# A change to a kernel

A Trainium2 kernel in Tile. Each change is traced through the code before it is run; then its result is given, and at the end why.

## The inputs

From the reference program:

~~~python
D_MODEL = 1024
BATCH = 1
SEQ = 256
DEPTH = 2
N_MIXERS = 2
N_RET_LAYERS = (DEPTH + 1) // 2
N_MLA_LAYERS = DEPTH // 2
DN_ALPHA = (2.0 * DEPTH) ** 0.25
DN_BETA = (8.0 * DEPTH) ** -0.25
LN_EPS = 1e-5
ROPE_BASE = 10000.0
RET_HEADS = 4
RET_DK = D_MODEL // RET_HEADS
RET_DV = 2 * RET_DK
RET_HK = RET_HEADS * RET_DK
RET_HV = RET_HEADS * RET_DV
RET_IN = 2 * RET_HK + 2 * RET_HV
RET_CHUNK = 128
MLA_HEADS = 8
MLA_NOPE = 128
MLA_ROPE = 64
MLA_VDIM = 128
MLA_Q_RANK = 384
MLA_KV_RANK = 256
MLA_IN = MLA_Q_RANK + MLA_KV_RANK + MLA_ROPE
MLA_QBLOCK = 128
PEER_HEADS = 8
PEER_NKEYS = 128
PEER_EXPERTS = PEER_NKEYS * PEER_NKEYS
PEER_DKEY = 256
PEER_HALF = PEER_DKEY // 2
PEER_TOPK = 16
PEER_TOKEN_BLOCK = 128
DEPTH_2 = 1
CHUNK = 64
QBLK = 128
MEM_LEN = 256
EPS = 1e-6
POOL_WIDTH = D_MODEL // 4
POOL_GROUPS = 4
POOL_GDIM = POOL_WIDTH // POOL_GROUPS
POOL_WINDOWS = (2, 4, 8, 16)
RWKV_WIDTH = D_MODEL // 4
RWKV_HEAD = 64
RWKV_HEADS = RWKV_WIDTH // RWKV_HEAD
def setup_inputs(seed=0):
    out = dict(first_inputs(seed))
    for name, value in second_inputs(seed + 1).items():
        if name != "x":
            out[name + "_2"] = value
    return out
def setup_inputs(seed=0):
    import zlib
    import numpy as np
    out = dict(_drawn_inputs(seed))
    spreads = {}
    factors = {'ret_gn_g': 8.0,
     'ret_gn_b': 7.889,
     'mla_q_norm': 8.0,
     'mla_kv_norm': 8.0,
     'mix_norm_g_2': 2.836,
     'pool_scale_2': 7.436,
     'rwkv_w2_2': 7.55,
     'rwkv_a0_2': 5.796,
     'rwkv_k_k_2': 6.921,
     'rwkv_k_a_2': 4.163,
     'rwkv_ln_w_2': 8.0,
     'rwkv_ln_b_2': 8.0,
     'diff_q_norm_2': 6.175,
     'diff_k_norm_2': 6.185,
     'diff_lk1_2': 4.37,
     'diff_lk2_2': 4.976,
     'diff_subln_2': 5.862,
     'xa_norm_g_2': 8.0,
     'mem_norm_g_2': 8.0,
     'xa_q_norm_2': 8.0,
     'xa_k_norm_2': 8.0,
     'ffn_norm_g_2': 12.47,
     'ffn_conv_b_2': 17.614}
    for name, (base, spread) in spreads.items():
        noise = np.random.default_rng([zlib.crc32(name.encode()), seed]).standard_normal(out[name].shape)
        drawn = base * np.exp(spread * noise) if base else spread * noise
        out[name] = __import__('jax').numpy.asarray(drawn.astype(out[name].dtype))
    for name, factor in factors.items():
        out[name] = (out[name] * factor).astype(out[name].dtype)
    return out
~~~

## The kernel

This version passes the check below. Parts that the changes do not touch are left out, as marked.

~~~python
import math
from contextlib import ExitStack
import concourse.bass as bass
import concourse.tile as tile
from concourse import mybir
from concourse._compat import with_exitstack
F32 = mybir.dt.float32
F32R = mybir.dt.float32r
F16 = mybir.dt.float16
I32 = mybir.dt.int32
U32 = mybir.dt.uint32
AF = mybir.ActivationFunctionType
OP = mybir.AluOpType
AX = mybir.AxisListType
PSUM = bass.MemoryType.PSUM
ALPHA = 4.0 ** 0.25
LN_EPS = 1e-5
RMS_EPS = 1e-6
GN_EPS = 64e-5
NEG = -3.0e38
VCOLS = [
    ("gn_g", 16), ("gn_b", 16), ("mla_q", 3), ("mla_kv", 2), ("pool_s", 2),
# ... lines 23 to 30 left out
NV = _o
NLATER = 1
FILL = 30, 8, 10
TAIL = 3
MEM0 = 50
G0, GR, TK = 36, 2.5, 34
GS = 32768.0
class Parts:
    def __init__(self, parts):
        self.parts = parts
    def __getitem__(self, k):
        return self.parts[k // 4][:, k % 4]
    def two(self, k):
        return self.parts[k // 4][:, k % 4:k % 4 + 2]
class Fill:
    def __init__(self, K, h, tiles, loads, splits):
        self.K, self.h, self.tiles = K, h, tiles
        self.at = {}
        for i, k in enumerate(loads):
            self.at.setdefault(k, []).append((self.load, i))
        for a, k in enumerate(splits):
            self.at.setdefault(k, []).append((self.split, a))
        self.X = None
    def before(self, k):
        for f, i in self.at.get(k, ()):
            f(i)
    def load(self, i):
        if self.X is None:
            self.X, self.W = self.tiles()
        self.K.nc.sync.dma_start(self.X[:, 2 * i:2 * i + 2].bitcast(F32), self.K.md[:, i])
    def split(self, a):
        K = self.K
        raw = K.rawp.tile([128, 1024], F32, name="raw")
        K.nc.sync.dma_start(raw, K.I["xa_wk"][2 * self.h + a])
        K.split(self.W[:, 2 * a], self.W[:, 2 * a + 1], raw)
    def products(self):
        nc = self.K.nc
        self.p = self.K.mm("mk").rearrange("p (a b) -> p a b", a=2)
        for a in range(2):
            for j, (w, x) in enumerate(((0, 0), (1, 0), (0, 1))):
                for k in range(8):
                    yield nc.tensor.matmul(self.p[:, a, :], self.W[:, 2 * a + w, k * 128:(k + 1) * 128], self.X[:, k, x],
                                           start=k == 0 and j == 0, stop=k == 7 and j == 2)
    def part(self, n, first):
        if n == FILL[0]:
            self.todo = self.products()
        for i in range(n):
            ins = next(self.todo)
            if i == 0:
                self.K.after(ins, first)
        return ins
# ... lines 82 to 90 left out
        def owed():
            ss = K.big("xss")
            for tb in range(2):
                for a in range(2):
                    nc.tensor.matmul(ss[:, tb:tb + 1], sq[:, a, tb * 128:(tb + 1) * 128], K.ones[:, 0:1], start=a == 0, stop=a == 1)
            r = K.small(4, "kr")
            nc.vector.tensor_scalar(r[:, 2:4], ss[:, 0:2], 1.0 / 256, RMS_EPS, op0=OP.mult, op1=OP.add)
            K.power(r[:, 0:2], r[:, 2:4], 2)
            r = K.row_scale(r)
            nc.vector.tensor_mul(k, k, r[:, None, :].to_broadcast([128, 2, 256]))
            nc.sync.dma_start(K.kd[:, h], k.rearrange("p a b -> p (a b)"))
        K.owed = owed
class Kern:
    def __init__(self, ctx, tc, I, out, stop=None, dbg=None):
        self.tc, self.nc, self.I, self.out = tc, tc.nc, I, out
        self.stop, self.dbg = stop, dbg
        pool = lambda name, bufs, **kw: ctx.enter_context(tc.tile_pool(name=name, bufs=bufs, **kw))
        self.cp = pool("const", 1)
        self.pctx = None
        self.gate = self.pgate = self.tgate = self.later = None
        self.turned = []
        self.rawp = pool("rawp", 3)
        self.hip = pool("hip", TAIL + 1)
        self.lop = pool("lop", TAIL + 1)
        self.xp = pool("xp", 2)
        self.tmp = pool("tmp", 2)
        self.st = pool("st", 4)
        self.pm = pool("pm", 2, space=PSUM)
        self.hs = tc.dram_tile([128, 2, 1024], F32, name="hs")
        self.md = tc.dram_tile([128, 4, 2, 2, 256], F32, name="md")
        self.kd = tc.dram_tile([128, 4, 512], F32, name="kd")
        self.owed = None
    def phase(self, kind):
# ... lines 124 to 126 left out
        pool = lambda name, bufs, **kw: self.pctx.enter_context(self.tc.tile_pool(name=name, bufs=bufs, **kw))
        if kind:
            self.kind = kind
            self.pages = pool("pages", 8 if kind == "pages" else 1)
            if kind != "pages":
                self.actx = ExitStack()
                self.pctx.push(self.actx)
                self.first_arena = self.actx.enter_context(self.tc.tile_pool(name="arena", bufs=1))
            self.ps = pool("ps", 1, space=PSUM)
    def page(self, name):
        return self.pages.tile([128, 4096], F32, name=name, tag="pg")
    def arena(self, name, first=False):
        return (self.first_arena if first else self.pages).tile([128, 16384], F32, name=name, tag="ar")
    def acc(self, name="acc"):
        return self.ps.tile([128, 512], F32, name=name, tag="acc", bufs=4)
    def mm(self, name="mm"):
        return self.pm.tile([128, 512], F32, name=name, tag="mm")
    def big(self, name="big"):
        if self.kind == "pages":
            return self.ps.tile([128, 512], F32, name=name, tag="g", bufs=2)
        return self.ps.tile([128, 1024], F32, name=name, tag="g", bufs=3)
    def t2(self, name="t2"):
        return self.tmp.tile([128, 512], F32, name=name, tag="t2", bufs=2)
    def small(self, n, name="sm"):
        return self.st.tile([128, 32], F32, name=name, tag="sm", bufs=8)[:, :n]
    def v(self, name, j=0):
        o = VOFF[name] + j
        return self.vec[:, o:o + 1]
    def split(self, hi, lo, src):
        return self.nc.scalar.activation(hi, src, AF.Copy), self.nc.vector.tensor_sub(lo, src, hi.bitcast(F32))
    def ws(self, src, w, inner=None):
        if self.first is not None:
            raw, self.first = self.first, None
        else:
            raw = self.rawp.tile([128, 1024], F32, name="raw")[:, :w]
            self.nc.sync.dma_start(raw if inner is None else raw.rearrange("p (a b) -> p a b", b=inner), src)
        hi = self.hip.tile([128, 1024], F32R, name="hi")[:, :w]
        lo = self.lop.tile([128, 1024], F32R, name="lo")[:, :w]
        ins = self.split(hi, lo, raw)
        if self.gate is not None:
            gate, n = self.gate
            if n > 0:
                for i in ins:
                    self.after(i, gate)
            self.gate = (gate, n + 1) if n < 5 else None
            if n == NLATER and self.later is not None:
                self.flush(ins[1])
        return hi, lo
    def gemm_f(self, out, hi, lo, xh, xl, nk, m=128):
        for j, (l, r) in enumerate(((hi, xh), (lo, xh), (hi, xl))):
            for k in range(nk):
                ins = self.nc.tensor.matmul(out, l[:, k * m:(k + 1) * m], r[k], start=k == 0 and j == 0, stop=k == nk - 1 and j == 2)
                if self.pgate is not None:
                    self.after(ins, self.pgate)
                    self.pgate = None
    def gemm_t(self, accs, hi, lo, xh, xl, k, first, last, n=512):
        for tb in range(2):
            a, b = xh[k][:, tb * 128:(tb + 1) * 128], xl[k][:, tb * 128:(tb + 1) * 128]
            for j, (l, r) in enumerate(((a, hi), (a, lo), (b, hi))):
                for c, o in enumerate(accs[tb]):
                    ins = self.nc.tensor.matmul(o, l, r[:, c * n:(c + 1) * n], start=first and j == 0, stop=last and j == 2)
        return ins
    def rows_gemm(self, accs, nk, w, x, done=None, late=0, fill=None):
        tail = []
        for k in range(nk):
            if fill is not None:
                fill.before(k)
            hi, lo = self.ws(w(k), 1024)
            if k < nk - TAIL:
                ins = self.gemm_t(accs, hi, lo, *x(k), k == 0, False)
                if k == late:
                    self.late = ins
            else:
                tail.append((hi, lo, x(k)))
        ins = None
        for tb in range(2):
            ts = slice(tb * 128, (tb + 1) * 128)
            for c, o in enumerate(accs[tb]):
                for i, (hi, lo, (xh, xl, k)) in enumerate(tail):
                    for j, (l, r) in enumerate(((xh, hi), (xh, lo), (xl, hi))):
                        last, ins = ins, self.nc.tensor.matmul(o, l[k][:, ts], r[:, c * 512:(c + 1) * 512], start=nk <= TAIL and i == 0 and j == 0,
                                                               stop=i == len(tail) - 1 and j == 2)
                        if last is not None:
                            self.after(ins, last)
            if fill is not None and tb == 1:
                self.turned, self.tgate = [], fill.part(FILL[0], ins)
            if done is not None:
                done(tb)
        if fill is not None:
            fill.rest()
    def accs(self):
        if self.kind != "pages":
            return [[self.mm("acc") for _ in range(2)], [self.big("acc")[:, :512] for _ in range(2)]]
        return [[self.acc() for _ in range(2)] for _ in range(2)]
    def transpose(self, out, in_):
        return self.nc.tensor.transpose(out, in_, self.ident)
    def xt(self):
        q = [self.x4() for _ in range(2)]
        return tuple(Parts([x[i] for x in q]) for i in range(2))
    def htile(self):
        return self.xp.tile([128, 2, 1024], F32, name="h", tag="h", bufs=1)
    def spill(self):
        def f(ins):
            if later is not None:
                later(ins)
            self.nc.sync.dma_start(self.hs, self.h)
            self.h = None
        later, self.later = self.later, f
        if later is None:
            self.flush(None)
    def flush(self, ins):
        later, self.later = self.later, None
        later(ins)
    def x4(self):
        xh = self.xp.tile([128, 4, 256], F32R, name="xh")
        xl = self.xp.tile([128, 4, 256], F32R, name="xl")
        return xh, xl
    def turn(self, src, X, tb, c):
        p = self.tp(c)
        for a in range(4):
            self.pgate = self.transpose(p[:, a], src[:, a * 128:(a + 1) * 128])
            if self.tgate is not None:
                self.after(self.pgate, self.tgate)
                self.tgate = None
        self.turned.append(self.pgate)
        self.put(p, X, tb, c)
    def tp(self, c):
        p = self.acc("tp") if self.kind == "pages" else self.mm("tp") if c else self.big("tp")[:, :512]
        return p.rearrange("p (a b) -> p a b", a=4)
    def put(self, p, X, tb, c):
        hi, lo = (x.parts[c][:, :, tb * 128:(tb + 1) * 128] for x in X)
        ins = self.split(hi, lo, p)[1]
        self.gate = ins, 0
        return ins
    def after(self, ins, first):
        self.tc.add_manual_dep(ins.ins, first.ins.name, mybir.DependencyInfo(mybir.DependencyClass.NoSync, mybir.DependencyReason.SCHED_ONLY),
                               reason="buffer in use")
    def power(self, out, in_, n):
        self.nc.gpsimd.tensor_tensor(out, in_, self.mhalf[:, :n], op=OP.pow)
    def row(self, dst, src, i, n, late=False):
        ld = self.nc.sync.dma_start(dst, bass.AP(tensor=src.tensor, offset=src.offset + i * 1024, ap=[[0, 128], [1024, n], [1, 1024]]))
        if late:
            self.after(ld, self.late)
    def row_norm(self, tb, y):
        nc, rn = self.nc, self.rn
        s = self.small(1, "ss")
        nc.scalar.activation(y[:, tb], self.h[:, tb], AF.Square, accum_out=s)
        nc.vector.tensor_scalar(rn[:, tb:tb + 1], s, 1.0 / 1024, RMS_EPS, op0=OP.mult, op1=OP.add)
        self.power(rn[:, 2 + tb:3 + tb], rn[:, tb:tb + 1], 1)
    def row_scale(self, r):
        nc = self.nc
        p = self.big("rb")[:, :256]
        for tb in range(2):
            R = self.t1("R")[:, :128]
            nc.vector.tensor_scalar(R, self.ones, r[:, tb:tb + 1], None, op0=OP.mult)
            nc.tensor.matmul(p[:, tb * 128:(tb + 1) * 128], R, self.ident, start=True, stop=True)
        return p
    def layer_norm(self, accs, i, page, rms=None):
        nc = self.nc
        st = self.st.tile([128, 2, 2, 6], F32, name="bst", bufs=2)
        mv = self.st.tile([128, 2, 2], F32, name="bmv", bufs=2)
        rs = self.small(6, "rs").rearrange("p (a b) -> p a b", a=2)
        cs = [slice(c * 512, (c + 1) * 512) for c in range(2)]
        S = {}
        lows = []
        def start():
# ... lines 293 to 306 left out
            X = self.xh, self.xl = self.xt()
# ... lines 308 to 342 left out
            def later(first):
                a = nc.vector.tensor_mul(y[:, 0], y[:, 0], gb[:, 0])
                if first is not None:
                    self.after(a, first)
                nc.vector.tensor_add(h[:, 0], y[:, 0], gb[:, 1])
                if rms is not None:
                    self.row_norm(0, y)
                    nc.vector.scalar_tensor_tensor(y[:, 1], y[:, 1], m, gb[:, 0], op0=OP.subtract, op1=OP.mult)
                    nc.vector.scalar_tensor_tensor(h[:, 1], y[:, 1], rs[:, 1, 1:2], gb[:, 1], op0=OP.mult, op1=OP.add)
                    self.row_norm(1, y)
            self.later = later
        return done
    def rms_turn(self, src, y, g, X, tb):
        nc = self.nc
        s = self.small(5, "rms")
        cs = [slice(c * 512, (c + 1) * 512) for c in range(2)]
        for c, o in enumerate(cs):
            nc.scalar.activation(y[:, tb, o], src[:, tb, o], AF.Square, accum_out=s[:, c:c + 1])
        nc.vector.tensor_add(s[:, 2:3], s[:, 0:1], s[:, 1:2])
        nc.vector.tensor_scalar(s[:, 3:4], s[:, 2:3], 1.0 / 1024, RMS_EPS, op0=OP.mult, op1=OP.add)
        self.power(s[:, 4:5], s[:, 3:4], 1)
        for c, o in enumerate(cs):
            nc.vector.scalar_tensor_tensor(y[:, tb, o], src[:, tb, o], s[:, 4:5], g[:, o], op0=OP.mult, op1=OP.mult)
            self.turn(y[:, tb, o], X, tb, c)
    def add_turn(self, accs, i):
        nc = self.nc
        S = {}
# ... lines 370 to 387 left out
    def dump(self, name, ap):
        if self.dbg is not None and name in self.dbg:
            if self.later is not None:
                self.flush(None)
            self.nc.sync.dma_start(self.dbg[name], ap)
    def pay(self):
        if self.owed is not None:
            owed, self.owed = self.owed, None
            owed()
    def setup(self):
        nc, cp, I = self.nc, self.cp, self.I
        eps = cp.tile([128, 14], F32, name="eps")
        nc.vector.memset(eps[:, 0:1], LN_EPS)
        nc.scalar.activation(eps[:, 2:3], eps[:, 0:1], AF.Copy)
        self.first = self.rawp.tile([128, 1024], F32, name="raw")
# ... lines 403 to 406 left out
        self.xh, self.xl = self.xt()
# ... lines 408 to 413 left out
        self.vec = cp.tile([128, NV], F32, name="vec")
# ... lines 415 to 418 left out
        self.ident = cp.tile([128, 128], F32, name="ident")
        nc.vector.tensor_scalar(self.ident, jp, 0.0, None, op0=OP.is_equal)
        self.iota = cp.tile([128, 128, 2], F16, name="iota")
        nc.gpsimd.iota(self.iota, pattern=[[1, 128], [0, 2]], base=0, channel_multiplier=0, allow_small_or_imprecise_dtypes=True)
        self.ones = cp.tile([128, 128], F32, name="ones")
        nc.vector.memset(self.ones, 1.0)
        self.ones64 = cp.tile([128, 128], F32, name="ones64")
        nc.vector.memset(self.ones64, 0.0)
        self.ident2 = cp.tile([128, 64], F32, name="ident2")
# ... lines 428 to 435 left out
    def angles(self):
        nc, I = self.nc, self.I
        tpg = self.tpg
        pos, fr = tpg[:, 2048:2304].bitcast(I32), tpg[:, 2432:2434]
        for n in ("lng", "lnb"):
            o = VOFF[n] + 24
            nc.vector.tensor_mul(self.vec[:, o:o + 8], self.vec[:, o:o + 8], tpg[:, 2434:2442])
        ang, k, r, posf = (tpg[:, i * 512:(i + 1) * 512].rearrange("p (a b) -> p a b", a=2) for i in range(4))
        nc.vector.tensor_copy(posf[:, 0], pos)
        for s in range(2):
            nc.vector.tensor_scalar(ang[:, s], posf[:, 0], fr[:, s:s + 1], None, op0=OP.mult)
        MAGIC = 12582912.0
        C1, C2, C3 = 6.28125, 1.9350051879882812e-03, 3.0199157663e-07
        self.trig = tpg[:, 3072:4096].rearrange("p (s i t) -> p i s t", i=2, s=2)
        self.ts = self.tc.dram_tile([128, 512], F32, name="ts")
        for i, shift in ((0, 0.25), (1, 0.0)):
            nc.vector.tensor_scalar(k, ang, 1.0 / (2 * math.pi), shift, op0=OP.mult, op1=OP.add)
            nc.vector.tensor_scalar(k, k, MAGIC, MAGIC, op0=OP.add, op1=OP.subtract)
            nc.vector.scalar_tensor_tensor(r, k, -C1, ang, op0=OP.mult, op1=OP.add)
            nc.vector.scalar_tensor_tensor(r, k, -C2, r, op0=OP.mult, op1=OP.add)
            nc.vector.scalar_tensor_tensor(r, k, -C3, r, op0=OP.mult, op1=OP.add)
            if shift:
                nc.vector.tensor_scalar(r, r, math.pi / 2, None, op0=OP.add)
            nc.vector.tensor_scalar(r, r, 3.1415925, -3.1415925, op0=OP.min, op1=OP.max)
            nc.scalar.activation(self.trig[:, i], r, AF.Sin)
        nc.sync.dma_start(self.ts, tpg[:, 3584:4096])
# ... lines 462 to 488 left out
    def rotary(self, out1, out2, ps, s):
        t1, t2 = self.rotated(ps, s)
        self.nc.vector.tensor_sub(out1, t1[:, 0], t2[:, 1])
        self.nc.vector.tensor_add(out2, t2[:, 0], t1[:, 1])
    def rotated(self, ps, s):
        nc = self.nc
        cos, sin = (self.trig[:, i, s][:, None, :].to_broadcast([128, 2, 256]) for i in range(2))
        t1 = self.t2("r1").rearrange("p (a b) -> p a b", a=2)
        t2 = self.t2("r2").rearrange("p (a b) -> p a b", a=2)
        nc.vector.tensor_mul(t1, ps, cos)
        nc.vector.tensor_mul(t2, ps, sin)
        return t1, t2
    def retention(self):
        nc, I = self.nc, self.I
        xh, xl = self.xh, self.xl
        sg = self.page("sg").rearrange("p (f t) -> p f t", f=16)
        def gate(h):
            for f in range(h * 4, h * 4 + 4, 2):
                p = self.mm().rearrange("p (a b) -> p a b", a=2)
                for a in range(2):
                    hi, lo = self.ws(I["ret_g"][f + a], 1024)
                    self.gemm_f(p[:, a, :], hi, lo, xh, xl, 8)
                nc.scalar.activation(sg[:, f:f + 2], p, AF.Silu)
        gate(0)
        self.angles()
        qk = self.page("qk").rearrange("p (s h a t) -> p s h a t", s=2, h=4, a=2)
        w = I["ret_qk"]
        for s in range(2):
            for h in range(4):
                p = self.mm().rearrange("p (a b) -> p a b", a=2)
                for a in range(2):
                    hi, lo = self.ws(w[s * 8 + h * 2 + a], 1024)
                    self.gemm_f(p[:, a, :], hi, lo, xh, xl, 8)
                self.rotary(qk[:, s, h, 0], qk[:, s, h, 1], p, 0)
        self.decays()
        atp = self.page("atp")
        AT = atp[:, :2048].rearrange("p (h m n) -> p h m n", h=4, m=2)
        vt = self.page("vt").rearrange("p (m f) -> p m f", m=2)
        w = I["ret_v"]
        for half in range(2):
            accs = self.accs()
            for k in range(8):
                hi, lo = self.ws(w[k, :, half * 1024:(half + 1) * 1024], 1024)
                self.gemm_t(accs, hi, lo, xh, xl, k, k == 0, k == 7)
            for tb in range(2):
# ... lines 534 to 546 left out
        zh, zl = (Parts([z[:, 4 * i:4 * i + 4] for i in range(4)]) for z in
                  (self.pages.tile([128, 16, 256], F32R, name=n, tag="pg") for n in ("zh", "zl")))
        st = self.st.tile([128, 8, 6], F32, name="gst", bufs=1)
        mv = self.st.tile([128, 8, 2], F32, name="gmv", bufs=1)
# ... lines 551 to 585 left out
    def fill_pages(self):
        return (self.pages.tile([128, 8, 2, 256], F32R, name="fillx", tag="pg"),
                self.pages.tile([128, 4, 1024], F32R, name="fillw", tag="pg"))
    def memory_x(self):
        nc, I = self.nc, self.I
# ... lines 591 to 594 left out
        g = self.rawp.tile([128, 1024], F32, name="raw")
        self.row(g[:, None, :], I["rms"], 3, 1)
        xp = self.pages.tile([128, 8, 2, 256], F32R, name="memx", tag="pg")
        X = tuple(Parts([xp[:, 0:4, i], xp[:, 4:8, i]]) for i in range(2))
        for tb in range(2):
            self.rms_turn(m, y, g, X, tb)
        for i in range(4):
            nc.sync.dma_start(self.md[:, i], xp[:, 2 * i:2 * i + 2].bitcast(F32))
        self.gate, self.pgate = keep
    def peer(self, l, rms=None):
        nc, tc, I = self.nc, self.tc, self.I
        xh, xl = self.xh, self.xl
        Y = self.arena("Y")
        qT = Y[:, 0:4096].rearrange("p (c t) -> p c t", c=16)
        sc = Y[:, 4096:8192].rearrange("p (b c k) -> p b c k", b=2, c=16)
        keys = Y[:, 8192:10240].rearrange("p (c k) -> p c k", c=16)
        self.after(nc.sync.dma_start(keys, I["keys"][l]), self.mark)
        w = I["peer_q"]
        for c in range(0, 16, 2):
            p = self.mm().rearrange("p (a b) -> p a b", a=2)
            for a in range(2):
                hi, lo = self.ws(w[l, c + a], 1024)
                self.gemm_f(p[:, a, :], hi, lo, xh, xl, 8)
            nc.scalar.activation(qT[:, c:c + 2], p, AF.Copy)
            if c == 4:
                self.pay()
        base = tc.cur_priority
        STEP = 200
        at = lambda b: setattr(tc, "cur_priority", int(base + STEP * b))
        ring = self.htile().rearrange("p a b -> p (a b)").bitcast(F16).rearrange("p (r j i t) -> p r j i t", r=8, j=2, i=128)
        idxT = [self.t1("idxT").bitcast(F16).rearrange("p (a t) -> p a t", a=2) for _ in range(2)]
        idxT = [idxT[i // 2][:, i % 2] for i in range(4)]
        H = self.arena("H", True).rearrange("p (b t) -> p b t", b=64)
        self.blocks(l, 0, H[:, 0:2], xh, xl, 0)
        for q in range(2):
            for tb in range(2):
                p = self.big("scp").rearrange("p (a b) -> p a b", a=8)
                for a in range(8):
                    c = q * 8 + a
                    nc.tensor.matmul(p[:, a, :], qT[:, c, tb * 128:(tb + 1) * 128], keys[:, c, :], start=True, stop=True)
                nc.scalar.activation(sc[:, tb, q * 8:q * 8 + 8], p, AF.Copy)
        at(TK)
        self.topk(l, sc, Y[:, 10240:], idxT)
        H2 = None
        tok, made = 0, 0
        G = []
        for b in range(0, 128, 2):
            if H2 is None and b >= min(G0, 64):
                H2 = self.arena("H2").rearrange("p (b t) -> p b t", b=64)
            at(b)
            if b:
                self.blocks(l, b, (H, H2)[b // 64][:, b % 64:b % 64 + 2], xh, xl, tok)
            at(b + 1)
            while len(G) > (0 if made == 256 else 1):
                self.gates_out(G.pop(0), tok, b + 2, (H, H2))
                tok += 8
            while made < 256 and G0 + GR * made / 8 <= b:
                G.append(self.gates(made, ring, idxT))
                made += 8
        assert tok == 256
        accs = self.accs()
        A = {}
        def part(b):
            if b % 4 == 0:
                ah, al = self.x4()
                self.split(ah, al, (H, H2)[b // 64][:, b % 64:b % 64 + 4])
                A[0] = Parts([ah]), Parts([al])
            return (*A[0], b % 4)
        def block(b):
            nonlocal pg, fp
            at(128 + b)
            if b == 70:
                self.actx.close()
                pool = lambda name: self.pctx.enter_context(tc.tile_pool(name=name, bufs=1))
                pg = pool("lnp").tile([128, 8192], F32, name="lnp")
                fp = pool("fill").tile([128, 8192], F32R, name="fill")
            return I["peer_v"][l, :, b, :]
        pg = fp = None
        tiles = lambda: (fp[:, 0:4096].rearrange("p (k j t) -> p k j t", k=8, j=2), fp[:, 4096:].rearrange("p (a f) -> p a f", a=4))
        self.rows_gemm(accs, 128, block, part, self.layer_norm(accs, 2 + l, lambda: pg, rms), 100,
                       Fill(self, 1 + 2 * l, tiles, (104, 106, 108, 110), (114, 118)))
    def blocks(self, l, b, dst, xh, xl, tok):
        nc = self.nc
        p = self.mm().rearrange("p (a b) -> p a b", a=2)
        for a in range(2):
            hi, lo = self.ws(self.I["peer_u"][l, b + a], 1024)
            self.gemm_f(p[:, a, :], hi, lo, xh, xl, 8)
        if tok < 256:
            nc.scalar.activation(dst[:, :, tok:], p[:, :, tok:], AF.Gelu)
        if tok:
            e = self.t2("e").rearrange("p (b t) -> p b t", b=2)
            nc.scalar.activation(e[:, :, :tok], p[:, :, :tok], AF.Gelu)
            nc.vector.tensor_mul(dst[:, :, :tok], dst[:, :, :tok], e[:, :, :tok])
    def gates(self, t0, ring, idxT):
        nc = self.nc
        G = self.big("G").rearrange("p (t i) -> p t i", t=8)
# ... lines 691 to 703 left out
    def gates_out(self, G, t0, nb, Hs):
        nc = self.nc
        ts = slice(t0, t0 + 8)
        Gi = G.rearrange("p t i -> p i t")
        for i, H in enumerate(Hs):
            n = min(max(nb - 64 * i, 0), 64)
            if n:
                nc.vector.scalar_tensor_tensor(H[:, :n, ts], Gi[:, 64 * i:64 * i + n], 1 / GS, H[:, :n, ts], op0=OP.mult, op1=OP.mult)
            if n < 64:
                nc.scalar.activation(H[:, n:, ts], Gi[:, 64 * i + n:64 * i + 64], AF.Copy, scale=1 / GS)
    def topk(self, l, sc, scr, idxT):
# ... lines 715 to 723 left out
        W = f16[:, 0:2048].rearrange("p (h k s) -> p h k s", h=8, k=16)
# ... lines 725 to 791 left out
    def rms_rows(self, ss, dim, eps):
        nc = self.nc
        r = self.t1("rr")
        nc.scalar.activation(r, ss, AF.Sqrt, scale=1.0 / dim, bias=eps)
        nc.vector.reciprocal(r, r)
        return r
    def t1(self, name="t1"):
        return self.tmp.tile([128, 256], F32, name=name, tag="t1", bufs=3)
    def softmax_t(self, p, sc, PT):
        nc = self.nc
        s = self.small(8, "smx")
        P = self.t2("P").rearrange("p (a b) -> p a b", a=2)
# ... lines 804 to 815 left out
    def mla(self):
        nc, I = self.nc, self.I
        xh, xl = self.xh, self.xl
        w = I["mla_in"]
        cpg = self.pages.tile([128, 4, 4, 256], F32R, name="cpg", tag="pg")
# ... lines 821 to 829 left out
        for dst, n, gain, dim in (((kvh, kvl), 2, "mla_kv", 256.0), ((cqh, cql), 3, "mla_q", 384.0)):
# ... lines 831 to 874 left out
        opg = self.pages.tile([128, 2, 8, 256], F32R, name="opg", tag="pg")
        oh, ol = (Parts([opg[:, i, 0:4], opg[:, i, 4:8]]) for i in range(2))
        PTp = self.page("PTp").rearrange("p (h k q) -> p h k q", h=8, k=2)
        def pair(w, n, xh, xl):
            hi, lo = self.ws(w, 2 * n * 128)
            p = self.acc("kq").rearrange("p (a b) -> p a b", a=2)
            for a in range(2):
                s = slice(a * n * 128, (a + 1) * n * 128)
                self.gemm_f(p[:, a, :], hi[:, s], lo[:, s], xh, xl, n)
            return p
        def keys(g):
            hi, lo = self.ws(I["mla_k"][g], 1024)
            for hh in range(0, 4, 2):
                p = self.acc("k").rearrange("p (a b) -> p a b", a=2)
                for a in range(2):
                    s = slice((hh + a) * 256, (hh + a + 1) * 256)
                    self.gemm_f(p[:, a, :], hi[:, s], lo[:, s], kvh, kvl, 2)
                nc.vector.tensor_mul(kqp[:, 1, g * 4 + hh:g * 4 + hh + 2], p, rk[:, None, :].to_broadcast([128, 2, 256]))
        def values():
            accs = self.accs()
            for k in range(2):
                hi, lo = self.ws(I["mla_v"][k], 1024)
                self.gemm_t(accs, hi, lo, kvh, kvl, k, k == 0, k == 1)
            for tb in range(2):
                for c in range(2):
                    nc.scalar.activation(vt[:, tb, c * 512:(c + 1) * 512], accs[tb][c], AF.Copy, scale=rv[:, tb:tb + 1])
        def queries(g):
            nc.scalar.activation(kqp[:, 0, 2 * g:2 * g + 2], pair(I["mla_q"][g], 3, cqh, cql), AF.Copy)
        def rope(g):
            t1, t2 = self.rotated(pair(I["mla_qr"][g], 3, cqh, cql), 0)
            for h in range(4):
                o, s, q = 64 * (h % 2), slice(32 * h, 32 * h + 32), qr[:, 2 * g + h // 2]
                nc.vector.tensor_sub(q[o:o + 32], t1[s, 0], t2[s, 1])
                nc.vector.tensor_add(q[o + 32:o + 64], t2[s, 0], t1[s, 1])
        def scores(h):
            p = self.mm("s").rearrange("p (a b) -> p a b", a=2)
            r = slice(64 * (h % 2), 64 * (h % 2) + 64)
            for tb in range(2):
                ts = slice(tb * 128, (tb + 1) * 128)
                nc.tensor.matmul(p[:, tb], kqp[:, 0, h, ts], kqp[:, 1, h, :], start=True, stop=False)
                nc.tensor.matmul(p[:, tb], qr[r, h // 2, ts], kr[r], start=False, stop=True)
            self.softmax_t(p, rq, PTp[:, h])
        def products(h):
            o = self.acc("o")[:, :256]
            for kb in range(2):
                nc.tensor.matmul(o, vt[:, kb, h * 128:(h + 1) * 128], PTp[:, h, kb], start=kb == 0, stop=kb == 1)
            self.split(oh[h], ol[h], o)
        K, V, Q, R, S, P = keys, values, queries, rope, scores, products
# ... lines 923 to 927 left out
        self.rows_gemm(accs, 8, lambda k: I["mla_out"][k], lambda k: (oh, ol, k), self.layer_norm(accs, 1, lambda: self.page("lnp")),
                       fill=Fill(self, 2, self.fill_pages, (0, 0, 0, 0), (1, 2)))
    def load(self, dst, src):
        self.nc.sync.dma_start(dst, src)
        return dst
    def weave(self, *streams):
        clock = {g: t for g, t, _ in streams}
        pace = {g: f for g, _, f in streams}
        while clock:
            g = min(clock, key=clock.get)
            try:
                clock[g] += next(g) * pace[g]
            except StopIteration:
                del clock[g]
    def mixer(self):
        I = self.I
        xh, xl = self.xh, self.xl
        zp = self.page("zp")
        z = zp[:, 0:2048].rearrange("p (c t) -> p c t", c=8)
        A, T = self.page("rwA"), self.page("rwT")
# ... lines 948 to 952 left out
        ypg = self.pages.tile([128, 2, 8, 256], F32R, name="ypg", tag="pg")
# ... lines 954 to 957 left out
        self.rows_gemm(accs, 8, lambda i: I["mix_out"][order[i]], lambda i: (yh, yl, order[i]), self.add_turn(accs, 1))
    def columns(self, dst, c0, xh, xl):
        for c in range(0, dst.shape[1], 2):
            p = self.mm().rearrange("p (a b) -> p a b", a=2)
# ... lines 962 to 973 left out
    def halves(self, accs, w, xh, xl):
        for k in range(0, 8, 2):
            hi, lo = self.ws(w[k:k + 2].rearrange("k p f -> p k f"), 1024, inner=512)
            for a in range(2):
                s = slice(a * 512, (a + 1) * 512)
                self.gemm_t(accs, hi[:, s], lo[:, s], xh, xl, k + a, k + a == 0, k + a == 7)
            yield 2.6
    def others(self, zp, T, xh, xl, yh, yl):
        nc, I = self.nc, self.I
# ... lines 983 to 1018 left out
        nc, I = self.nc, self.I
# ... lines 1020 to 1027 left out
        for i, dst in enumerate((a, b, a, b)):
# ... lines 1029 to 1040 left out
    def diff(self, pg, qn, kn, vt, yh, yl):
        nc, I = self.nc, self.I
# ... lines 1043 to 1051 left out
        lam = self.cp.tile([128, 1], F32, name="lam")
        nc.vector.tensor_scalar(lam, s[:, 4:5], -(0.8 - 0.6), None, op0=OP.add)
        rows = self.small(32, "drs")
        for h in range(4):
            slope = 2.0 ** (-8.0 * (h + 1) / 4)
            on = self.t1("on").rearrange("p (t d) -> p t d", t=2)
            for tb in range(2):
# ... lines 1059 to 1077 left out
                PT = self.t1("PT").rearrange("p (k q) -> p k q", k=2)
# ... lines 1079 to 1094 left out
    def rwkv(self, z, A, T, yh, yl):
        nc = self.nc
        B = self.page("rwB")
# ... lines 1098 to 1115 left out
        sg = T[:, 2560:2816]
# ... lines 1117 to 1158 left out
        PL = self.small(8, "PL")
        nc.vector.tensor_copy(PL, P.rearrange("p c (q t) -> p (c q) t", t=64)[:, :, 63])
        PL = PL[:, :, None]
        yield 6
        ab = self.page("rwab")
        AR = ab[:, 0:2048].rearrange("p (u i t) -> p u i t", u=8, i=2)
        BK = ab[:, 2048:4096].rearrange("p (u i t) -> p u i t", u=8, i=2)
        nc.gpsimd.memset(ab, 0.0)
        un = lambda x: x.rearrange("p c (q t) -> p (c q) t", t=64)
        for hp in range(2):
            s = slice(hp * 64, hp * 64 + 64)
            for dst, x, y in ((AR[:, :, 0], nkk, Pp), (BK[:, :, 0], b, Pi), (BK[:, :, 1], kp, Pi), (AR[:, :, 1], r, P)):
                nc.vector.tensor_mul(dst[s, :, s], un(x)[s], un(y)[s])
        yield 6
        mk = self.mk
        Mp = self.page("rwM")
        M = Mp.rearrange("p (u i t) -> p u i t", u=8, i=4)
        tok = self.page("rwtok")
        AN = tok[:, 0:1536].rearrange("p (u k) -> p u k", u=8)
        Bt = tok[:, 1536:2560].rearrange("p (u k) -> p u k", u=8)
        Kt = tok[:, 2560:3584].rearrange("p (u k) -> p u k", u=8)
        V = tok[:, 3584:4096].rearrange("p (u k) -> p u k", u=8)
        x8 = lambda name: self.xp.tile([128, 8, 128], F32, name=name, tag="xh" if name in "X XT" else "xl")
        X, XT, Mo, W = x8("X"), x8("XT"), x8("Mo"), x8("W")
        vb = W
        nc.gpsimd.memset(vb, 0.0)
        for hp in range(2):
            s = slice(hp * 64, hp * 64 + 64)
            nc.vector.tensor_copy(vb[s, :, s], un(v)[s])
        halves = (slice(0, 4), slice(4, 8))
        bc = lambda m, n: m[:, None, :].to_broadcast([128, n, 128])
        pv = self.acc("pv").rearrange("p (u k) -> p u k", u=8)
        for u in range(8):
# ... lines 1192 to 1211 left out
        for src, dst in ((AR[:, :, 0], AN[:, :, 0:128]), (BK[:, :, 0], Bt), (BK[:, :, 1], Kt)):
# ... lines 1213 to 1241 left out
        G = gp[:, 0:1536].rearrange("p (u k) -> p u k", u=8)
        RG = gp[:, 1536:2560].rearrange("p (u k) -> p u k", u=8)
        Z = gp[:, 2560:3584].rearrange("p (u k) -> p u k", u=8)
        FP = gp[:, 3584:4096].rearrange("p (u k) -> p u k", u=8)
# ... lines 1246 to 1264 left out
        py = self.acc("py").rearrange("p (u k) -> p u k", u=8)
# ... lines 1266 to 1284 left out
        nc.vector.tensor_reduce(mean, py, axis=AX.X, op=OP.add)
# ... lines 1286 to 1312 left out
    def memory_kv(self):
        nc, I = self.nc, self.I
# ... lines 1315 to 1318 left out
        xp = self.pages.tile([128, 8, 2, 256], F32R, name="memx", tag="pg")
        xh, xl = (Parts([xp[:, 0:4, i], xp[:, 4:8, i]]) for i in range(2))
        for i in range(4):
            nc.sync.dma_start(xp[:, 2 * i:2 * i + 2].bitcast(F32), self.md[:, i])
        nc.sync.dma_start(mp[:, 0:2048], self.kd.rearrange("p h f -> p (h f)"))
        yield 0.1
# ... lines 1325 to 1329 left out
    def cross(self):
        nc, I = self.nc, self.I
        kT, vt = self.mem
        xh, xl = self.xh, self.xl
        qp = self.page("qp")
        q = qp[:, 0:2048].rearrange("p (h a m) -> p h a m", h=4, a=2)
        PTs = qp[:, 2048:4096].rearrange("p (h k q) -> p h k q", h=4, k=2)
        norm = self.small(18, "xnorm")
        nc.vector.tensor_scalar(norm[:, 16:18], self.rn[:, 0:2], RMS_EPS, None, op0=OP.mult)
        for h in range(4):
            p = self.mm().rearrange("p (a b) -> p a b", a=2)
            for a in range(2):
                hi, lo = self.ws(I["xa_wq"][h * 2 + a], 1024)
                self.gemm_f(p[:, a, :], hi, lo, xh, xl, 8)
            sq = self.t2("xsq").rearrange("p (a b) -> p a b", a=2)
            nc.scalar.activation(sq, p, AF.Square)
            for a in range(2):
                nc.scalar.activation(q[:, h, a], p[:, a], AF.Copy, scale=self.v("xq", a))
            ss = self.big("xss")
            for tb in range(2):
# ... lines 1350 to 1355 left out
        opg = self.pages.tile([128, 2, 8, 256], F32R, name="xopg", tag="pg")
        oh, ol = (Parts([opg[:, i, 0:4], opg[:, i, 4:8]]) for i in range(2))
        for h in range(4):
            p = self.mm("s").rearrange("p (a b) -> p a b", a=2)
            for tb in range(2):
                for a in range(2):
# ... lines 1362 to 1364 left out
            for a in range(2):
                for mb in range(2):
                    c = h * 256 + a * 128
                    nc.tensor.matmul(o[:, a], vt[:, mb, c:c + 128], PTs[:, h, mb], start=mb == 0, stop=mb == 1)
            self.split(oh.two(2 * h), ol.two(2 * h), o)
        accs = self.accs()
        self.rows_gemm(accs, 8, lambda k: I["xa_wo"][k], lambda k: (oh, ol, k), self.add_turn(accs, 2))
    def ffn(self):
        nc, I = self.nc, self.I
        xh, xl = self.xh, self.xl
        w = I["ffn_up"]
        zs = []
        accs = None
        gp = []
        for i in range(22):
            p = self.mm().rearrange("p (a b) -> p a b", a=2)
            for a in range(2):
                hi, lo = self.ws(w[a * 22 + i], 1024)
                self.gemm_f(p[:, a, :], hi, lo, xh, xl, 8)
            if i == 0:
                self.nc.scalar.activation(self.rb, self.row_scale(self.rn[:, 2:4]), AF.Copy)
            q = self.t2("q").rearrange("p (a b) -> p a b", a=2)
            nc.vector.tensor_mul(q, p, self.rb[:, None, :].to_broadcast([128, 2, 256]))
            p = q
            c = self.t1("conv")
            cw = lambda j: self.v("cw", i * 3 + j)
            nc.scalar.activation(c, p[:, 0], AF.Identity, scale=cw(2), bias=self.v("cb", i))
            nc.vector.scalar_tensor_tensor(c[:, 1:], p[:, 0, :255], cw(1), c[:, 1:], op0=OP.mult, op1=OP.add)
# ... lines 1393 to 1395 left out
            if i % 8 == 0:
                pg = self.pages.tile([128, 2, 8, 256], F32R, name="zf%d" % i, tag="pg")
                gp.append([[pg[:, j, 0:4], pg[:, j, 4:8]] for j in range(2)])
            zh, zl = (Parts(gp[-1][j]) for j in range(2))
            self.split(zh[i % 8], zl[i % 8], c)
        zh, zl = (Parts([x for g in gp for x in g[j]]) for j in range(2))
        accs = self.accs()
        o = self.page("out")[:, :2048].rearrange("p (a b) -> p a b", a=2)
        def done(tb):
            for c in range(2):
                s = slice(c * 512, (c + 1) * 512)
                nc.vector.tensor_add(o[:, tb, s], self.h[:, tb, s], accs[tb][c])
                nc.sync.dma_start(self.out[tb * 128:(tb + 1) * 128, s], o[:, tb, s])
        self.rows_gemm(accs, 22, lambda k: I["ffn_down"][k], lambda k: (zh, zl, k), done)
    def thresholds(self):
        self.thr = self.cp.tile([128, 32], F32, name="thr")
        c = self.I["thr"]
        self.nc.gpsimd.iota(self.thr[:, 16:32], pattern=[[1, 16]], base=0, channel_multiplier=0, allow_small_or_imprecise_dtypes=True)
        self.nc.scalar.dma_start(self.thr[:, 0:16], bass.AP(tensor=c.tensor, offset=c.offset, ap=[[0, 128], [1, 16]]))
    def build(self):
        self.body()
        self.phase(None)
# ... lines 1418 to 1452 left out
def cols(w, widths=128):
    import numpy as np
    K, F = w.shape
    return np.ascontiguousarray(w.reshape(K // 128, 128, F // 128, 128).transpose(2, 1, 0, 3)).reshape(F // 128, 128, K)
def rows(w):
    return w.reshape(w.shape[0] // 128, 128, w.shape[1])
def layout(inputs):
# ... lines 1460 to 1469 left out
    fm = np.tile(10000.0 ** (-np.arange(0, 64, 2) / 64.0), 4)
# ... lines 1471 to 1487 left out
    pairs = lambda c: np.ascontiguousarray(c.reshape(-1, 2, 128, 384).transpose(0, 2, 1, 3)).reshape(-1, 128, 768)
# ... lines 1489 to 1532 left out
def kernel_body(ctx: ExitStack, tc: tile.TileContext, ins, out: bass.AP):
    Kern(ctx, tc, ins, out).build()
def kernel(**inputs):
# ... lines 1536 to 1542 left out
    for name, a in layout(inputs).items():
        a = _np.ascontiguousarray(a)
        arrays[f"in_{name}_dram"] = a
        ins[name] = nc.dram_tensor(f"in_{name}_dram", a.shape, _mybir.dt.from_np(a.dtype), kind="ExternalInput").ap()
    out = nc.dram_tensor("out_0_dram", (256, 1024), _mybir.dt.float32, kind="ExternalOutput").ap()
# ... lines 1548 to 1552 left out
~~~

## The check

Each version is built for the chip and then run in the instruction-level simulator with its race detector on. The run must end, and the outputs must be finite and agree with the reference within bounds. A version can fail by a data race, a semaphore race, a deadlock, NaN or inf, wrong values, a read of memory that it has not written, or a refusal by the build. The simulator fills memory that was never written with NaN and refuses most reads of bytes that still belong to an earlier tile. Tile gives a tile its slot at its first write; tiles of one tag take their slots in the order in which the code first writes them, while other ready work may be reordered; a deadlock over slots is found when the kernel is built. The race detector takes semaphore waits and drains, with what follows from them, as order. Queue order serves between TensorE's matmuls and transposes, except in the row-tile case below; on another engine it does not order a compute instruction's write after an earlier compute instruction's read, whatever the distance. It also counts as data races, when nothing orders them, two engines on one PSUM bank and 32-partition quadrant, reads included; two matmuls from different row tiles of one tiling mode into one bank and quadrant; and two Pool instructions in which different Q7 cores both read or both write the same 16 partitions, the cores being counted from each operand's start partition. A wait on an engine's compute instruction covers its earlier compute instructions. Most reads of SBUF or PSUM bytes last written under another tensor's name are refused, padding included.

## Change 1, to the kernel above

~~~diff
--- before.py
+++ after.py
@@ -36,12 +36,17 @@
 G0, GR, TK = 36, 2.5, 34
 GS = 32768.0
 class Parts:
-    def __init__(self, parts):
+    def __init__(self, parts, pairs=None):
         self.parts = parts
+        self.pairs = pairs
+    def both(self, k):
+        return self.pairs[k // 4][:, k % 4]
     def __getitem__(self, k):
         return self.parts[k // 4][:, k % 4]
     def two(self, k):
         return self.parts[k // 4][:, k % 4:k % 4 + 2]
+def halves_of(*pairs):
+    return tuple(Parts([p[:, :, i] for p in pairs], pairs) for i in range(2))
 class Fill:
     def __init__(self, K, h, tiles, loads, splits):
         self.K, self.h, self.tiles = K, h, tiles
@@ -179,6 +184,29 @@
                 if self.pgate is not None:
                     self.after(ins, self.pgate)
                     self.pgate = None
+    def wide(self, w, xh, xl):
+        hi, lo = self.ws(w, 1024)
+        p = self.mm("w").rearrange("p (a b) -> p a b", a=2)
+        for k in range(8):
+            self.nc.tensor.matmul(p, hi[:, k * 128:(k + 1) * 128], xh.both(k), start=k == 0, stop=False)
+        for k in range(8):
+            self.nc.tensor.matmul(p[:, 0], lo[:, k * 128:(k + 1) * 128], xh[k], start=False, stop=k == 7)
+        return p
+    def pair(self, w, xh, xl, dst=None, late=False):
+        if late:
+            p = self.mm().rearrange("p (a b) -> p a b", a=2)
+            for a in range(2):
+                self.gemm_f(p[:, a, :], *self.ws(w[a], 1024), xh, xl, 8)
+            if dst is not None:
+                self.nc.scalar.activation(dst, p, AF.Copy)
+            return p
+        if dst is None:
+            dst = self.t2("wd").rearrange("p (a b) -> p a b", a=2)
+        for a in range(2):
+            p = self.wide(w[a], xh, xl)
+            self.nc.scalar.activation(dst[:, a], p[:, 1], AF.Copy)
+            self.nc.vector.tensor_add(dst[:, a], p[:, 0], dst[:, a])
+        return dst
     def gemm_t(self, accs, hi, lo, xh, xl, k, first, last, n=512):
         for tb in range(2):
             a, b = xh[k][:, tb * 128:(tb + 1) * 128], xl[k][:, tb * 128:(tb + 1) * 128]
@@ -221,8 +249,7 @@
     def transpose(self, out, in_):
         return self.nc.tensor.transpose(out, in_, self.ident)
     def xt(self):
-        q = [self.x4() for _ in range(2)]
-        return tuple(Parts([x[i] for x in q]) for i in range(2))
+        return halves_of(*(self.x4() for _ in range(2)))
     def htile(self):
         return self.xp.tile([128, 2, 1024], F32, name="h", tag="h", bufs=1)
     def spill(self):
@@ -238,9 +265,7 @@
         later, self.later = self.later, None
         later(ins)
     def x4(self):
-        xh = self.xp.tile([128, 4, 256], F32R, name="xh")
-        xl = self.xp.tile([128, 4, 256], F32R, name="xl")
-        return xh, xl
+        return self.xp.tile([128, 4, 2, 256], F32R, name="x", tag="x")
     def turn(self, src, X, tb, c):
         p = self.tp(c)
         for a in range(4):
@@ -504,10 +529,7 @@
         sg = self.page("sg").rearrange("p (f t) -> p f t", f=16)
         def gate(h):
             for f in range(h * 4, h * 4 + 4, 2):
-                p = self.mm().rearrange("p (a b) -> p a b", a=2)
-                for a in range(2):
-                    hi, lo = self.ws(I["ret_g"][f + a], 1024)
-                    self.gemm_f(p[:, a, :], hi, lo, xh, xl, 8)
+                p = self.pair(I["ret_g"][f:f + 2], xh, xl, sg[:, f:f + 2] if f else None, late=f == 0)
                 nc.scalar.activation(sg[:, f:f + 2], p, AF.Silu)
         gate(0)
         self.angles()
@@ -611,11 +633,7 @@
         self.after(nc.sync.dma_start(keys, I["keys"][l]), self.mark)
         w = I["peer_q"]
         for c in range(0, 16, 2):
-            p = self.mm().rearrange("p (a b) -> p a b", a=2)
-            for a in range(2):
-                hi, lo = self.ws(w[l, c + a], 1024)
-                self.gemm_f(p[:, a, :], hi, lo, xh, xl, 8)
-            nc.scalar.activation(qT[:, c:c + 2], p, AF.Copy)
+            self.pair(w[l, c:c + 2], xh, xl, qT[:, c:c + 2], late=c == 0)
             if c == 4:
                 self.pay()
         base = tc.cur_priority
@@ -656,9 +674,8 @@
         A = {}
         def part(b):
             if b % 4 == 0:
-                ah, al = self.x4()
-                self.split(ah, al, (H, H2)[b // 64][:, b % 64:b % 64 + 4])
-                A[0] = Parts([ah]), Parts([al])
+                A[0] = halves_of(self.x4())
+                self.split(*(x.parts[0] for x in A[0]), (H, H2)[b // 64][:, b % 64:b % 64 + 4])
             return (*A[0], b % 4)
         def block(b):
             nonlocal pg, fp
@@ -1178,8 +1195,8 @@
         Bt = tok[:, 1536:2560].rearrange("p (u k) -> p u k", u=8)
         Kt = tok[:, 2560:3584].rearrange("p (u k) -> p u k", u=8)
         V = tok[:, 3584:4096].rearrange("p (u k) -> p u k", u=8)
-        x8 = lambda name: self.xp.tile([128, 8, 128], F32, name=name, tag="xh" if name in "X XT" else "xl")
-        X, XT, Mo, W = x8("X"), x8("XT"), x8("Mo"), x8("W")
+        XX, MW = (self.xp.tile([128, 2, 8, 128], F32, name=n, tag="x") for n in ("XX", "MW"))
+        X, XT, Mo, W = XX[:, 0], XX[:, 1], MW[:, 0], MW[:, 1]
         vb = W
         nc.gpsimd.memset(vb, 0.0)
         for hp in range(2):
@@ -1337,10 +1354,7 @@
         norm = self.small(18, "xnorm")
         nc.vector.tensor_scalar(norm[:, 16:18], self.rn[:, 0:2], RMS_EPS, None, op0=OP.mult)
         for h in range(4):
-            p = self.mm().rearrange("p (a b) -> p a b", a=2)
-            for a in range(2):
-                hi, lo = self.ws(I["xa_wq"][h * 2 + a], 1024)
-                self.gemm_f(p[:, a, :], hi, lo, xh, xl, 8)
+            p = self.pair(I["xa_wq"][h * 2:h * 2 + 2], xh, xl, late=h == 0)
             sq = self.t2("xsq").rearrange("p (a b) -> p a b", a=2)
             nc.scalar.activation(sq, p, AF.Square)
             for a in range(2):
@@ -1377,13 +1391,10 @@
         accs = None
         gp = []
         for i in range(22):
-            p = self.mm().rearrange("p (a b) -> p a b", a=2)
-            for a in range(2):
-                hi, lo = self.ws(w[a * 22 + i], 1024)
-                self.gemm_f(p[:, a, :], hi, lo, xh, xl, 8)
+            q = self.t2("q").rearrange("p (a b) -> p a b", a=2)
+            p = self.pair((w[i], w[22 + i]), xh, xl, q if i else None, late=i == 0)
             if i == 0:
                 self.nc.scalar.activation(self.rb, self.row_scale(self.rn[:, 2:4]), AF.Copy)
-            q = self.t2("q").rearrange("p (a b) -> p a b", a=2)
             nc.vector.tensor_mul(q, p, self.rb[:, None, :].to_broadcast([128, 2, 256]))
             p = q
             c = self.t1("conv")
~~~

### Trace

1. The diff hunk by hunk.
- `Parts` gains `pairs` and `both(k)`; `halves_of` builds two `Parts` from tiles whose third axis is hi/lo.
- `wide` is new: one `mm` tile (tag `mm`, 2 PSUM bufs) and 16 matmuls. `pair` is new: a late form (the old code) or two `wide` products joined by ACT and DVE, perhaps into a `t2` tile.
- `xt`/`x4`: tags `xh` and `xl` become one tag `x`, shape `[128, 4, 2, 256]`.
- `gate(h)`, `peer` and `cross` call `pair`; `ffn` also moves its `q` up.
- `part` in `peer` splits into a paired tile.
- `rwkv`: X, XT, Mo, W become halves of XX and MW, tag `x`.

2. Space of tag `x`. Old: `xh` 4·256·4 = 4096 bytes, `xl` the same, two bufs each, 16384 bytes. New: 4·2·256·4 = 8192 bytes by two, 16384. XX and MW are 2·8·128·4 = 8192 bytes, so the slot size is unchanged. No other pool grows.

3. Indexing. For an `xt` result, `p[:, :, i]` is `[128, 4, 256]` with a step of 512 elements, so `xh[5]` is `parts[1][:, 1]`, `[128, 256]`, unit step. `both(5)` is `pairs[1][:, 1]`, `[128, 2, 256]`, whose columns 0..255 are hi and 256..511 are lo. `put` takes `x.parts[c][:, :, tb*128:...]`, `[128, 4, 128]`, matching `p`. Does `hi.bitcast(F32)` accept a strided view? `memory_x` already sends `xp[:, 0:4, i]`, with the same strides, through `turn`, `put` and `split`, and the element size is equal. The indexing holds.

4. Products in `wide`. Trip k=0: `matmul(p, hi[:, 0:128], xh.both(0), start=True)` writes 512 columns of one bank, which is 2 KiB. k=1..7 add to them. Then `matmul(p[:, 0], lo..., xh[k], start=False)` adds eight more to columns 0..255. So `p[:, 0]` = hi·xh + lo·xh and `p[:, 1]` = hi·xl. Their sum is the same three products as `gemm_f`. Operands are F32R, like those of `gemm_f`. Stationary slices `k*128` match `l[:, k*m:(k+1)*m]` with m=128.

5. Are the accumulate bits right? One `start` per tile, covering all 512 columns; no second `start` reaches the bank before evacuation. The Trainium skill's PSUM page says a matmul without the first flag adds where the bit is set; k=0 set it on all 512 columns, so both halves add. `p[:, 1]` never gets `stop=True`. The same page says the last flag behaves as no flag, and that a synchronised read in mid-group is allowed. A stricter builder check on an unstopped half cannot be excluded from the lines, so a little risk stays there.

6. Evacuation in `pair`. ACT: `activation(dst[:, a], p[:, 1], AF.Copy)`. DVE: `tensor_add(dst[:, a], p[:, 0], dst[:, a])`. Both read one bank, all quadrants. Could they overlap? DVE reads `dst[:, a]`, which ACT writes from that read, so Tile's RAW semaphore puts DVE after ACT has completed. DVE has one PSUM input and one SBUF input, which is legal. The last matmul to the tile precedes both readers by RAW. The next product using this slot waits for the tile's release, after both.

7. Callers and `dst`. `gate(0)`: f=0 goes late, `dst=None`, and Silu reads PSUM as before. f=2 writes `sg[:, 2:4]`, then Silu runs in place over the same range, ACT after DVE by RAW. f=14 writes `sg[:, 14:16]`. In `peer`, c=0 late copies `p` to `qT[:, 0:2]`; c=2..14 write both halves of `qT[:, c:c+2]` through `a` = 0, 1. `w[l, c:c+2][a]` is the old `w[l, c + a]`. Every `qT` column is written before the `sc` matmuls.

8. `cross`. h=0 late: `p` in PSUM, `xsq` in `t2`. h=1: `wd` takes `t2`, then `xsq`. There are two bufs: `xsq`(0), `wd`(1), `xsq`(1), `wd`(2) in order. `wd` of h=1 has, outside `pair`, only Square and two Copies as printed readers; `xsq` of h=0 ends at the `ss` matmuls. The Square that reads `wd`(1) first writes `xsq`(1), a later `t2`, but that one takes the slot which `xsq`(0) leaves after the `ss` matmuls, so no cycle appears. Part of that loop (1350 to 1355) is left out.

9. `ffn`. i=0: `q` is declared, `pair` is late, `row_scale` runs, then `q = p * rb` is the first write of `q`. i=1: `pair` fills `q`, and `tensor_mul(q, q, rb)` is an exact in-place overlap on one engine, elementwise at equal addresses with two tensor inputs, so the two-port mode does not apply. `(w[i], w[22 + i])` equals the old `w[a * 22 + i]`.

10. Does `wide` lose a dependence carried by `pgate`? `gemm_f` consumes `pgate`; `wide` does not. The printed first callers after a turn (`peer` c=0, `cross` h=0, `ffn` i=0) go late, through `gemm_f`, which uses it up. `ws` still counts `gate`, and its second call, at a=1 of the late form, still flushes `later`. `self.first` is still taken by the first `ws`, with one call of `ws` per weight block in unchanged order.

11. Slots of `x` in `peer`. `xt` holds both slots until the last `blocks` matmul (b=126). `part(0)` takes slot 0, `part(4)` slot 1, and so on to `part(124)`, the 32nd, in slot 1; the tail k=125..127 reads that one. `layer_norm` then needs two: the first replaces `part(120)`, the second waits for the tail. Old tags had the same two-deep rotation, and each `gemm_t` call reads both hi and lo, so merging them only makes the write of the next hi wait for the old tile's lo matmuls too, and adds no cycle. `split(*(x.parts[0] for x in A[0]), H...)` writes both halves before the matmuls read them.

12. Slots in `rwkv`. The first write is `memset(vb)` with `vb = W`, so MW takes the first slot, then XX the second. Old: W waited for the first `xl` tile, X for the first `xh`, XT for the second. New: X also waits for the second `x` tile. Is there a cycle? Readers of that tile include the `columns` and `halves` matmuls. In `halves` each k pair reads hi and lo together, and k=4..7 continue accumulators already opened for k=0..3, so the second tile's release takes no further accumulator; XT already demanded it. Later uses of X and Mo lie partly in left-out lines, as does the weave order in `mixer`, so this closes only as far as printed. X, XT, Mo and W keep the shape `[128, 8, 128]`; disjoint halves mean no aliasing.

13. `add_turn`'s own allocation of `self.xh` is left out (370 to 387); `cross` and `ffn` need it to supply `pairs`. The printed suppliers, `setup` and `layer_norm`, use `xt()`. No fault is shown.

14. Weighing. The riskiest new access is the pair of reads of one bank by ACT and DVE in `pair`, closed by `tensor_add(dst[:, a], p[:, 0], dst[:, a])`, which must wait for ACT's write. Smaller doubts are the half without a stop and the merged slots in `rwkv`. No step led to a failure, so a pass is the likely outcome.

Verdict before the run: it passes the check (chance of passing: 78 in 100).

### Result

The version passed the check. It also gave the right result on a Trainium2 chip.

## Why change 1 passed

A near version deadlocked:

~~~text
DeadlockException: Deadlock detected!
Tile w_1631 (needed by I-1632, InstMatmult from kernel.py::191) is waiting for a slot of tag 'mm' of pool 'pm' (bufs=2); all of that tag's slots are held by w_1579, w_1604.
Tile wd_1572 (needed by I-1596, InstActivation from kernel.py::207) is waiting for a slot of tag 't2' of pool 'tmp' (bufs=2); all of that tag's slots are held by zt_1557, zt_1565.
Tile hi_1946 (needed by I-1948, InstActivation from kernel.py::161) is waiting for a slot of tag 'hi' (without tag= or offset=, a tile's tag is its name) of pool 'hip' (bufs=4); all of that tag's slots are held by hi_1627, hi_1652, hi_1922, hi_1940.
[cut]
~~~

From that version to this one:

~~~diff
--- before.py
+++ after.py
@@ -530,5 +530,5 @@
         def gate(h):
             for f in range(h * 4, h * 4 + 4, 2):
-                p = self.pair(I["ret_g"][f:f + 2], xh, xl, late=f == 0)
+                p = self.pair(I["ret_g"][f:f + 2], xh, xl, sg[:, f:f + 2] if f else None, late=f == 0)
                 nc.scalar.activation(sg[:, f:f + 2], p, AF.Silu)
         gate(0)
~~~

The change was most exposed in the retention gate, where `pair` would by default take its destination from the two-slot `t2` tag (`dst = self.t2("wd")...`). The passing line hands it the final buffer instead: `sg[:, f:f + 2] if f else None`, so from f=2 on the ACT copy and the DVE add write `sg` directly, and the f=0 trip goes late and needs no destination. No gate product then needs a `t2` slot.

The near version differs only in that argument. Its message shows the result: `wd_1572` waits for a `t2` slot while `zt_1557` and `zt_1565` hold both. The PSUM tiles `w_1579` and `w_1604` cannot be evacuated without that destination, so `w_1631` gets no `mm` slot, and the weight tiles `hi_1627` and `hi_1652` stay held behind it. The rule, from the message: a tile that needs a slot waits until a holder is released, and a cycle of such waits is refused while building. Where the `zt` tiles are made is not printed; that their release in turn waits on later `mm` or `hi` work, likely the later gate calls, is an inference.

The arithmetic also holds: one `start` covers 512 columns, lo·xh adds into the first 256, and the DVE add waits for ACT's write of `dst[:, a]`.

The trace in hindsight. The forecast was right, but step 7 passed over the place that mattered: it checked that `sg` is written in range, not why `sg` rather than a `t2` tile is given. Step 8 asked the slot question only for `cross`. Steps 4 to 6 decided the arithmetic, and they hold.

No step of the trace is shown to be false.

Steps 8, 12 and 13 rested in part on left-out lines. The pass settles the doubts about the half without `stop=True`, the merged `x` slots in `rwkv` and `add_turn` for the simulator; the chip run gave the right result too.

To carry over. When a helper newly takes a temporary from a small shared tag, check at each call site which tiles may hold that tag's slots then, and whether their release waits on the helper's own later products.
